# A change to a kernel

A Trainium2 kernel in Tile for eight cores. Each change is traced through the code before it is run; then its result is given, and at the end why.

## The inputs

From the reference program:

~~~python
D_MODEL = 1024
BATCH = 1
SEQ = 512
DEPTH = 1
N_META = 16
ATTN_HEADS = 4
ATTN_HEAD_DIM = 64
ATTN_VALUE_DIM = 2 * ATTN_HEAD_DIM
ATTN_WIDTH = ATTN_HEADS * ATTN_VALUE_DIM
CONV_WIDTH = D_MODEL - ATTN_WIDTH
CONV_K = 3
MIX_WIDTH = ATTN_WIDTH + CONV_WIDTH
IN_PROJ_WIDTH = 3 * ATTN_WIDTH + 3 * CONV_WIDTH
N_EXPERTS = 16
EC_CAPACITY_FACTOR = 2
D_FF_EXPERT = 2 * D_MODEL
ROPE_THETA = 10000.0
Q_BLOCK = 128
NORM_EPS = 1e-6
kernel_name = "hymba_diffattn_shortconv_ec_moe"
_drawn_inputs = setup_float32
def setup_float32(seed: int = 0) -> dict:
    key = jax.random.key(0)
    ks = jax.random.split(key, 20)
    f32 = jnp.float32
    nrm = lambda k, shape, s: jax.random.normal(k, shape, f32) * s
    gain = lambda k, shape: 1.0 + 0.02 * jax.random.normal(k, shape, f32)
    return {
        "x": nrm(ks[0], (BATCH, SEQ, D_MODEL), 1.0),
        "meta_tokens": nrm(ks[1], (N_META, D_MODEL), 1.0),
        "mix_norm_g": gain(ks[2], (DEPTH, D_MODEL)),
        "w_in": nrm(ks[3], (DEPTH, D_MODEL, IN_PROJ_WIDTH), D_MODEL ** -0.5),
        "conv_w": nrm(ks[4], (DEPTH, CONV_K, CONV_WIDTH), CONV_K ** -0.5),
        "lambda_q1": nrm(ks[5], (DEPTH, ATTN_HEAD_DIM), 0.1),
        "lambda_k1": nrm(ks[6], (DEPTH, ATTN_HEAD_DIM), 0.1),
        "lambda_q2": nrm(ks[7], (DEPTH, ATTN_HEAD_DIM), 0.1),
        "lambda_k2": nrm(ks[8], (DEPTH, ATTN_HEAD_DIM), 0.1),
        "attn_subln_g": gain(ks[9], (DEPTH, ATTN_VALUE_DIM)),
        "w_out": nrm(ks[10], (DEPTH, MIX_WIDTH, D_MODEL), MIX_WIDTH ** -0.5),
        "ffn_norm_g": gain(ks[11], (DEPTH, D_MODEL)),
        "w_router": nrm(ks[12], (DEPTH, D_MODEL, N_EXPERTS), D_MODEL ** -0.5),
        "w_gate": nrm(ks[13], (DEPTH, N_EXPERTS, D_MODEL, D_FF_EXPERT), D_MODEL ** -0.5),
        "w_up": nrm(ks[14], (DEPTH, N_EXPERTS, D_MODEL, D_FF_EXPERT), D_MODEL ** -0.5),
        "w_down": nrm(ks[15], (DEPTH, N_EXPERTS, D_FF_EXPERT, D_MODEL), D_FF_EXPERT ** -0.5),
        "final_norm_g": gain(ks[16], (D_MODEL,)),
    }
def setup_float32(seed=0):
    import zlib
    import numpy as np
    out = dict(_drawn_inputs(seed))
    spreads = {}
    factors = {'lambda_q1': 8.0,
     'lambda_k2': 2.9,
     'attn_subln_g': 5.13,
     'ffn_norm_g': 4.893,
     'final_norm_g': 2.848}
    for name, (base, spread) in spreads.items():
        noise = np.random.default_rng([zlib.crc32(name.encode()), seed]).standard_normal(out[name].shape)
        drawn = base * np.exp(spread * noise) if base else spread * noise
        out[name] = __import__('jax').numpy.asarray(drawn.astype(out[name].dtype))
    for name, factor in factors.items():
        out[name] = (out[name] * factor).astype(out[name].dtype)
    return out
def setup_inputs():
    return {k: jnp.asarray(v).astype(jnp.bfloat16) for k, v in setup_float32(0).items()}
~~~

## The kernel

This version passes the check below.

~~~python
import contextlib
import ml_dtypes
import numpy as np
import concourse.bass as bass
from concourse import mybir
from concourse.libnrt import PhysicalAddress, get_dma_mask_from_physical, logical_to_physical_core_id
BF = mybir.dt.bfloat16
F16 = mybir.dt.float16
F32 = mybir.dt.float32
ALU = mybir.AluOpType
ACT = mybir.ActivationFunctionType
AX = mybir.AxisListType
GROUPS = [list(range(8))]
L = 528
CAP = 66
OWN = 64
OT = 80
D = 1024
KT = 8
TILES = [(16, 128), (144, 128), (272, 128), (400, 128), (0, 16)]
HALVES = [(0, 272), (272, 256)]
TINY = 1.5e-38
RING = 14
def input_shard_spec():
    ax = ("core_a", "core_b", "hbm")
    return {
        "w_gate": (None, ax, None, None),
        "w_up": (None, ax, None, None),
        "w_down": (None, ax, None, None),
    }
def _tables():
    j = np.arange(32, dtype=np.float32)
    inv = np.float32(10000.0) ** (-(2.0 * j) / np.float32(64.0))
    ang = np.arange(L, dtype=np.float32)[None, :] * inv.astype(np.float32)[:, None]
    cos = np.cos(ang).astype(np.float32)
    sin = np.sin(ang).astype(np.float32)
    esel = np.zeros((8, 32, 2, 128), dtype=np.float32)
    for c in range(8):
        for q in range(2):
            for z in range(2):
                esel[c, 16 * z + 2 * c + q, q, :] = 1.0
    return np.stack([cos, sin], axis=1), esel
def kernel(tc, ins, outs):
    nc = tc.nc
    V, S, G, T, SP = nc.vector, nc.scalar, nc.gpsimd, nc.tensor, nc.sync
    out = outs[0]
    x = ins["x"][0]
    meta = ins["meta_tokens"]
    w_in = ins["w_in"][0]
    cossin, esel = _tables()
    bf = ml_dtypes.bfloat16
    cs_d = nc.inline_tensor(cossin, name="cossin_tab")
    esel_d = nc.inline_tensor(esel.astype(np.float16), name="esel_tab")
    def sync_dep(a, b):
        tc.add_manual_dep(
            a.ins, b.ins.name,
            mybir.DependencyInfo(mybir.DependencyClass.Sync, mybir.DependencyReason.DATA),
            reason="pace",
        )
    with contextlib.ExitStack() as es:
        cp = es.enter_context(tc.sbuf_pool(name="const", bufs=1))
        ring = es.enter_context(tc.sbuf_pool(name="ring", bufs=RING))
        sp = es.enter_context(tc.sbuf_pool(name="work", bufs=1))
        rp = es.enter_context(tc.sbuf_pool(name="rot", bufs=3))
        rq = es.enter_context(tc.sbuf_pool(name="rq", bufs=4))
        acs = contextlib.ExitStack()
        ps2 = acs.enter_context(tc.psum_pool(name="ps2", bufs=2))
        ps1 = acs.enter_context(tc.psum_pool(name="ps1", bufs=2))
        psa = acs.enter_context(tc.psum_pool(name="psa", bufs=1))
        def big(name, dt=F32, shape=(128, 2, 512)):
            return ps2.tile(list(shape), dt, name=name, tag="big")
        def acc(name, dt=F32, shape=(128, 2, 512)):
            return psa.tile(list(shape), dt, name=name, tag="acc")
        def small(name, shape, dt=F32):
            return ps1.tile(list(shape), dt, name=name, tag="small")
        class Slab:
            def __init__(self, pool, nbytes, name, tag):
                self.ap = pool.tile([128, nbytes // 4], F32, name=name, tag=tag)[:]
                self.pos = 0
            def take(self, shape, dt=F32):
                size = 4 if dt == F32 else 2
                n = int(np.prod(shape[1:])) * size
                w = self.ap[0:shape[0], self.pos // 4:(self.pos + n + 3) // 4]
                self.pos += (n + 3) // 4 * 4
                assert self.pos <= self.ap.shape[1] * 4, (self.pos, self.ap.shape)
                w = w if dt == F32 else w.bitcast(dt)
                w = w[:, 0:n // size]
                if len(shape) == 2:
                    return w
                lab = "abcd"[:len(shape) - 1]
                kw = {ch: v for ch, v in zip(lab, shape[1:])}
                return w.rearrange("p (" + " ".join(lab) + ") -> p " + " ".join(lab), **kw)
        def rtile(name, shape, dt=F32):
            return Slab(rq, 2112, name, "rq").take(shape, dt)
        def fslab(name):
            return Slab(ring, 8192, name, "ring")
        F0, F1, F2, F3, F4, F5, F6 = [fslab(f"F{i}") for i in range(7)]
        T1 = Slab(sp, 16896, "T1a", "T1")
        T2 = Slab(sp, 16384, "T2a", "T2")
        T3 = Slab(sp, 18432, "T3a", "T3")
        T4 = Slab(sp, 10560, "T4a", "T4")
        ms = contextlib.ExitStack()
        ET = mybir.EngineType
        ms.enter_context(tc.manual_schedule(engines={ET.PE, ET.Activation, ET.DVE, ET.Pool, ET.SP}))
        xown = sp.tile([128, KT, OT], BF, name="xown")
        xt = T3.take([128, 5, D], BF)
        wqk = F0.take([128, KT, 2, 64], BF)
        wv = F1.take([128, KT, 128], BF)
        wx = F3.take([128, KT, 3, 64], BF)
        csT = F0.take([128, 2, L])
        cosT, sinT = csT[:, 0, :], csT[:, 1, :]
        ident = cp.tile([128, 128], BF, name="ident")
        gmix = cp.tile([8, 128], BF, name="gmix")
        grow = cp.tile([32, 128], BF, name="grow")
        lamv = cp.tile([1, 4, 64], BF, name="lamv")
        eselT = cp.tile([32, 2, 128], F16, name="eselT")
        gfr = cp.tile([1, D], BF, name="gfr")
        onesr = cp.tile([1, OWN], BF, name="onesr")
        epsT = cp.tile([128, 512], BF, name="epsT")
        iotaT = cp.tile([128, CAP], BF, name="iotaT")
        warm = cp.tile([1, 8], F32, name="warm")
        ss = sp.tile([128, 5], F32, name="ss")
        dm = cp.tile([128, 512], BF, name="dm")
        G.memset(ident[:], 0.0)
        G.affine_select(ident[:], ident[:], [[-1, 128]], ALU.not_equal, 1.0, base=0, channel_multiplier=1)
        V.memset(dm[:], 0.0)
        V.memset(warm[:], 0.0)
        V.memset(ss[:], 1.0)
        V.memset(grow[:], 0.0)
        S.dma_start(out=gmix[:], in_=ins["mix_norm_g"].rearrange("o (k p) -> (o k) p", p=128))
        S.dma_start(out=xt[0:16, 4, :], in_=meta[:, :])
        S.activation(warm[:], warm[:], ACT.Exp)
        for i in range(4):
            SP.dma_start(out=xt[:, i, :], in_=x[128 * i:128 * i + 128, :])
        SP.dma_start(out=csT[0:32], in_=cs_d[:, :, :])
        wo_a = T3.take([128, 4, D], BF)
        wo_c = T2.take([128, 8, D], BF)
        wo = ins["w_out"][0]
        pid = nc.sync.partition_id()
        gid = nc.gpsimd.partition_id()
        def wcol(dst, off, n, mul):
            SP.dma_start(out=dst, in_=w_in[:, bass.ds(mul + off, n)].rearrange("(k p) f -> p k f", p=128))
        wcol(wqk[:, :, 0, :], 0, 64, pid * 64)
        wcol(wqk[:, :, 1, :], 512, 64, pid * 64)
        wcol(wv, 1024, 128, (pid // 2) * 128)
        for b in (2, 0, 1):
            wcol(wx[:, :, b, :], 1536 + 512 * b, 64, pid * 64)
        prev = [SP.dma_start(out=wo_a, in_=wo[0:512, :].rearrange("(h p) d -> p h d", p=128))]
        SP.dma_start(out=grow[17:20, 0:64], in_=ins["conv_w"][0][:, bass.ds(pid * 64, 64)])
        SP.dma_start(out=grow[8:16, :], in_=ins["ffn_norm_g"].rearrange("o (k p) -> (o k) p", p=128))
        SP.dma_start(out=grow[16:17, :], in_=ins["attn_subln_g"][:, :])
        prev.append(SP.dma_start(out=wo_c[0:64], in_=wo[512:1024, :].rearrange("(r p) d -> p r d", p=64)))
        gu = {}
        wdt = {}
        def paced(dst, src):
            d = SP.dma_start(out=dst, in_=src)
            depth = 4 if len(prev) < 2 + 4 * RING else 8
            if len(prev) > depth:
                sync_dep(d, prev[-depth])
            prev.append(d)
        extra = {}
        def load(j):
            e, w = divmod(j, 12)
            if j in (14, 16):
                tag = "T1" if j == 14 else "T3"
                extra[0] = Slab(sp, 16896 if j == 14 else 18432, f"W{j}", tag)
            t = extra[0] if 14 <= j < 18 else Slab(ring, 8192, f"W{j}", "ring")
            if w < 8:
                for nm in ("w_gate", "w_up"):
                    p = gu[nm, e, w] = t.take([128, KT, 256], BF)
                    for hf in range(2):
                        yield
                        paced(p[:, 4 * hf:4 * hf + 4, :],
                              ins[nm][0, e][512 * hf:512 * hf + 512, 256 * w:256 * w + 256].rearrange("(k p) f -> p k f", p=128))
            else:
                q = w - 8
                p = wdt[e, q] = t.take([128, 16, 256], BF)
                for c in range(4):
                    yield
                    paced(p[:, 4 * c:4 * c + 4, :],
                          ins["w_down"][0, e][512 * c:512 * c + 512, 256 * q:256 * q + 256].rearrange("(k p) d -> p k d", p=128))
        def stream():
            for j in range(24):
                yield from load(j)
            while True:
                yield
        pieces = stream()
        next(pieces)
        loaded = [0]
        def load_to(n):
            while loaded[0] < min(int(4 * n), 96):
                next(pieces)
                loaded[0] += 1
        wr16 = rtile("wr16", [16, 64, 16], BF)
        smalls = [
            (wr16, ins["w_router"][0].rearrange("(a p) e -> a p e", p=64)),
            *((lamv[:, i, :], ins[n][:, :]) for i, n in enumerate(("lambda_q1", "lambda_q2", "lambda_k1", "lambda_k2"))),
            (eselT[:], esel_d[bass.ds(pid, 1), :, :, :].rearrange("o p a b -> (o p) a b")),
            (gfr[:], ins["final_norm_g"][None, :]),
        ]
        for i, (dst, src) in enumerate(smalls):
            load_to((i + 2) / 2)
            SP.dma_start(out=dst, in_=src)
        load_to(RING - 7)
        def zero_bank(ap, m, n):
            T.matmul(ap, zz[:, 0:m], zz[:, 0:n], start=True, stop=False)
        zz = cp.tile([128, 400], BF, name="zz")
        neghalf = cp.tile([128, 8], F32, name="neghalf")
        onesf = cp.tile([128, 128], F32, name="onesf")
        onesb = cp.tile([128, 1], BF, name="onesb")
        Kc = cp.tile([128, 4], F32, name="Kc")
        identf = cp.tile([128, 128], F32, name="identf")
        identh = cp.tile([128, 128], F16, name="identh")
        G.memset(neghalf[:], -0.5)
        G.memset(onesb[:], 1.0)
        for i in range(4):
            G.memset(Kc[:, i:i + 1], 511.0 - 128.0 * i)
        V.memset(zz[:], 0.0)
        V.memset(onesr[:], 1.0)
        epsb = cp.tile([128, 1], F32, name="epsb")
        V.memset(epsb[:], 1e-6 / 0.64)
        V.memset(onesf[:], 1.0)
        wqh = F1.take([128, KT, 128], F16)
        wql = F1.take([128, KT, 128], F16)
        qhi = F1.take([128, L], F16)
        wvh = F2.take([128, KT, 128], F16)
        wvl = F2.take([128, KT, 128], F16)
        qlo = F2.take([128, L], BF)
        ksh = F2.take([128, L], F16)
        klsh = F2.take([128, L], BF)
        R2 = F3.take([64, L])
        vh = F3.take([128, 5, 129], F16)
        vl = F3.take([128, 5, 128], F16)
        up = F4.take([64, L + 2])
        ccs = F4.take([64, L])
        cv = F4.take([64, L])
        chl = F4.take([128, 8, OT], F16)
        osb = F5.take([OT, 8, 128])
        Rb = F5.take([128, L])
        wch = F6.take([128, KT, 128], F16)
        wcl = F6.take([128, KT, 128], F16)
        wcc = F6.take([128, KT, 128], F16)
        G.memset(up, 0.0)
        G.memset(ksh, 0.0)
        G.memset(klsh, 0.0)
        G.memset(klsh[32:33, :], 256.0)
        G.memset(vh, 1.0)
        def dummy(t, n, w=512):
            for _ in range(n):
                T.matmul(t[:, 0, 0:w], dm[:, 0:128], dm[:, 0:w], start=True, stop=True)
        dacc = acc("dacc")
        dummy(dacc, 6)
        junk = rtile("junk", [128, D], BF)
        xT = T1.take([128, KT, L], BF)
        rstd = sp.tile([128, 5], F32, name="rstd")
        gm = cp.tile([128, KT], F32, name="gm")
        g1 = cp.tile([128, KT], F32, name="g1")
        g2 = cp.tile([128, KT], F32, name="g2")
        gsplit = [
            lambda: V.tensor_scalar(g2[:], gm[:], 2097153.0, None, op0=ALU.mult),
            lambda: V.tensor_tensor(g1[:], g2[:], gm[:], op=ALU.subtract),
            lambda: V.tensor_tensor(g1[:], g2[:], g1[:], op=ALU.subtract),
            lambda: V.tensor_tensor(g2[:], gm[:], g1[:], op=ALU.subtract),
        ]
        def row_rstd(c):
            G.tensor_scalar(rstd[:, c], ss[:, c], 1.0 / D, 1e-6, op0=ALU.mult, op1=ALU.add)
            G.tensor_tensor(rstd[:, c], rstd[:, c], neghalf[:, c], op=ALU.pow)
        def table_rows(t):
            for n in (32, 64):
                G.tensor_copy(t[n:2 * n], t[0:n])
        gps = big("gps", BF, (128, 8))
        for i in (0, 1, 2, 4, 3):
            t0, n = TILES[i]
            tp = small("tp", [128, KT, 128], BF)
            for k in range(KT):
                T.transpose(tp[:, k, 0:n], xt[:n, i, 128 * k:128 * k + 128], ident[:n, :n])
            if i == 0:
                T.transpose(gps[:, 0:8], gmix[:, :], ident[0:8, 0:8])
            V.tensor_copy(xT[:, :, t0:t0 + n], tp[:, :, 0:n])
            if i == 0:
                V.tensor_copy(gm[:], gps[:, 0:8])
            else:
                gsplit.pop(0)()
            S.activation(junk[:n, :], xt[:n, i, :], ACT.Square, accum_out=ss[:n, i:i + 1])
            dummy(dacc, (0, 1, 1, 4, 1)[i])
        row_rstd(slice(0, 3))
        table_rows(cosT)
        row_rstd(slice(3, 5))
        table_rows(sinT)
        def compare_tables():
            G.iota(iotaT[:], [[1, CAP]], base=0, channel_multiplier=0, allow_small_or_imprecise_dtypes=True)
            G.memset(epsT[:], TINY)
            G.affine_select(epsT[:, 0:128], epsT[:, 0:128], [[1, 128]], ALU.is_gt, 0.0, base=0, channel_multiplier=-1)
            for i in (1, 2, 3):
                e3 = epsT[:, 128 * i:128 * i + 128].rearrange("p (a b) -> p a b", b=16)
                G.affine_select(e3, e3, [[16, 8], [0, 16]], ALU.is_ge, 0.0, base=15, channel_multiplier=-1)
        def qk_split(k):
            src = wqk[:, k].rearrange("p t (h j) -> p t h j", h=2)
            V.tensor_scalar(wqh[:, k].rearrange("p (h t j) -> p t h j", h=2, t=2), src, g1[:, k:k + 1], None, op0=ALU.mult)
            S.activation(wql[:, k].rearrange("p (h t j) -> p t h j", h=2, t=2), src, ACT.Copy, scale=g2[:, k:k + 1])
        for k in range(KT):
            qk_split(k)
        V.tensor_copy(identf[:], ident[:])
        def proj1(dst, hb, w, first, last):
            h0, hn_ = HALVES[hb]
            for k in range(KT):
                T.matmul(dst(hb), w[:, k, :], xT[:, k, h0:h0 + hn_], start=(first and k == 0), stop=(last and k == KT - 1))
        Rps = big("Rps")
        qkp = big("qkp")
        qkd = lambda hb: qkp[:, hb, 0:HALVES[hb][1]]
        proj1(qkd, 0, wqh, True, False)
        proj1(qkd, 1, wqh, True, False)
        for i in (4, 0, 1, 2, 3):
            t0, n = TILES[i]
            hb, c0 = (0, t0) if t0 < 272 else (1, t0 - 272)
            T.matmul(Rps[:, hb, c0:c0 + n], rstd[:n, i:i + 1].to_broadcast([n, 128]), identf[:n, :n], start=True, stop=True)
        proj1(qkd, 0, wql, False, True)
        proj1(qkd, 1, wql, False, True)
        for k in range(KT):
            V.tensor_scalar(wvh[:, k], wv[:, k], g1[:, k:k + 1], None, op0=ALU.mult)
        for k in range(KT):
            V.tensor_scalar(wvl[:, k], wv[:, k], g2[:, k:k + 1], None, op0=ALU.mult)
        V.tensor_copy(identh[:], ident[:])
        cosR, sinR = cosT, sinT
        for hb, (h0, hn_) in enumerate(HALVES):
            hs = slice(h0, h0 + hn_)
            S.copy(Rb[:, hs], Rps[:, hb, 0:hn_])
            G.tensor_tensor(sinR[:, hs], Rb[:, hs], sinT[:, hs], op=ALU.mult)
            V.tensor_tensor(cosR[:, hs], Rps[:, hb, 0:hn_], cosT[:, hs], op=ALU.mult)
        rt = [F5.take([128, 272]), rtile("rt", [128, 272])]
        rt2 = [F0.take([128, 272]), F6.take([128, 272])]
        for k in range(KT):
            S.activation(wcc[:, k, 64:128], wx[:, k, 2, :], ACT.Copy, scale=g2[:, k:k + 1])
        for hb, (h0, hn_) in enumerate(HALVES):
            hs = slice(h0, h0 + hn_)
            t1, t2 = rt[hb], rt2[hb]
            V.tensor_tensor(t1[:, 0:hn_], qkp[:, hb, 0:hn_], cosR[:, hs], op=ALU.mult)
            V.scalar_tensor_tensor(t2[0:64, 0:hn_], qkp[64:128, hb, 0:hn_], -1.0, sinR[0:64, hs], op0=ALU.mult, op1=ALU.mult)
            V.tensor_tensor(t2[64:128, 0:hn_], qkp[0:64, hb, 0:hn_], sinR[64:128, hs], op=ALU.mult)
            V.tensor_tensor(t1[:, 0:hn_], t1[:, 0:hn_], t2[:, 0:hn_], op=ALU.add)
            S.copy(qhi[:, hs], t1[:, 0:hn_])
            for b in (0, 64):
                S.copy(ksh[b:b + 32, hs], t1[b + 32:b + 64, 0:hn_])
        for k in range(KT):
            V.tensor_scalar(wcc[:, k, 0:64], wx[:, k, 2, :], g1[:, k:k + 1], None, op0=ALU.mult)
        G.tensor_tensor(wcl, wx[:, :, 0:2, :].rearrange("p k b f -> p k (b f)"), g2[:].unsqueeze(2).to_broadcast([128, KT, 128]), op=ALU.mult)
        compare_tables()
        vps = acc("vps", shape=(128, 8, 128))
        vsl = (0, 1, 4, 5, 6)
        mx = sp.tile([128, 5], BF, name="mx")
        def vproj(i):
            t0, n = TILES[i]
            m = 0
            for w in (wvh, wvl):
                for k in range(KT):
                    T.matmul(vps[:n, vsl[i], :], xT[:, k, t0:t0 + n], w[:, k, :], start=(m == 0), stop=(m == 15))
                    m += 1
        def maxpass(i):
            t0, n = TILES[i]
            sps = big("sps")
            for hv in range(2):
                T.matmul(sps[:n, hv, 0:264], qhi[:, t0:t0 + n], ksh[:, 264 * hv:264 * hv + 264], start=True, stop=True)
            V.reduce_max(mx[:n, i:i + 1], sps[:n, :, 0:264], axis=AX.XY)
        for i in range(4):
            vproj(i)
        maxpass(0)
        maxpass(1)
        vproj(4)
        for i, (t0, n) in enumerate(TILES):
            S.activation(vh[:n, i, 0:128], vps[:n, vsl[i], :], ACT.Copy, scale=rstd[:n, i:i + 1])
        for k in range(KT):
            V.tensor_scalar(wch[:, k], wx[:, k, 0:2, :].rearrange("p b f -> p (b f)"), g1[:, k:k + 1], None, op0=ALU.mult)
        ccps = [small(f"ccp{hb}", [128, 272]) for hb in range(2)]
        ccd = lambda hb: ccps[hb][:, 0:HALVES[hb][1]]
        proj1(ccd, 0, wcc, True, True)
        maxpass(2)
        proj1(ccd, 1, wcc, True, True)
        for i, (t0, n) in enumerate(TILES):
            V.scalar_tensor_tensor(vl[:n, i, :], vps[:n, vsl[i], :], rstd[:n, i:i + 1], vh[:n, i, 0:128], op0=ALU.mult, op1=ALU.subtract)
        maxpass(3)
        maxpass(4)
        xbp = acc("xbp")
        xbd = lambda hb: xbp[:, hb, 0:HALVES[hb][1]]
        proj1(xbd, 0, wch, True, False)
        for hb, (h0, hn_) in enumerate(HALVES):
            hs = slice(h0, h0 + hn_)
            V.tensor_tensor(qlo[:, hs], rt[hb][:, 0:hn_], qhi[:, hs], op=ALU.subtract)
            for b in (0, 64):
                G.tensor_copy(klsh[b:b + 32, hs], qlo[b + 32:b + 64, hs])
        G.tensor_tensor(R2, Rb[0:64, :], Rb[0:64, :], op=ALU.mult)
        proj1(xbd, 0, wcl, False, True)
        mrow = big("mrow")
        for i, (t0, n) in enumerate(TILES):
            hb, c0 = (0, t0) if t0 < 272 else (1, t0 - 272)
            T.matmul(mrow[0:1, hb, c0:c0 + n], mx[:n, i:i + 1], ident[:n, :n], start=True, stop=True)
        for hb, (h0, hn_) in enumerate(HALVES):
            V.tensor_scalar(qhi[32:33, h0:h0 + hn_], mrow[0:1, hb, 0:hn_], -1.0 / 256, None, op0=ALU.mult)
        proj1(xbd, 1, wch, True, False)
        for hb, (h0, hn_) in enumerate(HALVES):
            hs = slice(h0, h0 + hn_)
            S.copy(cv[:, hs], ccps[hb][64:128, 0:hn_])
        G.tensor_copy(xown[:, :, 0:64], xT[:, :, bass.ds(gid * 64 + 16, 64)])
        G.tensor_copy(xown[:, :, 64:80], xT[:, :, 0:16])
        ph = T4.take([128, 5, L], F16)
        pl = T4.take([128, 5, L], F16)
        def oac(i):
            return oA[:, i, :] if i < 3 else oB[:] if i == 3 else o4
        def scores(i):
            t0, n = TILES[i]
            sps = big("sps")
            for hv in range(2):
                cs = slice(264 * hv, 264 * hv + 264)
                T.matmul(sps[:n, hv, 0:264], ksh[:, t0:t0 + n], qlo[:, cs], start=True, stop=False)
                T.matmul(sps[:n, hv, 0:264], ksh[:, t0:t0 + n], qhi[:, cs], start=False, stop=False)
                T.matmul(sps[:n, hv, 0:264], klsh[:, t0:t0 + n], qhi[:, cs], start=False, stop=True)
            pfs[i] = rtile("pf", [128, L])
            two = lambda t: t.rearrange("p (a b) -> p a b", a=2)
            S.activation(two(ph[:n, i, :]), sps[:n, :, 0:264], ACT.Exp, scale=0.125)
            S.activation(two(pfs[i])[:n], sps[:n, :, 0:264], ACT.Exp, scale=0.125)
        pfs = {}
        def pl_sub(i):
            n = TILES[i][1]
            V.tensor_tensor(pl[:n, i, :], pfs[i][:n, :], ph[:n, i, :], op=ALU.subtract)
        def pv_part(i, qi, last=False):
            t0, n = TILES[i]
            q0, qn = TILES[qi]
            o = oac(qi)
            qs = slice(q0, q0 + qn)
            if not last:
                T.matmul(o[:qn], ph[:n, i, qs], vh[:n, i, :], start=False, stop=False)
                T.matmul(o[:qn, 0:128], ph[:n, i, qs], vl[:n, i, :], start=False, stop=False)
            else:
                T.matmul(o[:qn], pl[:n, i, qs], vh[:n, i, :], start=False, stop=(i == 4 and qi in (2, 3, 4)))
        def pv(i):
            for grp in ((0, 1, 2), (3,)) if i == 4 else ((0, 1, 2, 3),):
                for last in (False, True):
                    for qi in grp:
                        pv_part(i, qi, last)
        def cc_evac(hb):
            h0, hn_ = HALVES[hb]
            hs = slice(h0, h0 + hn_)
            V.tensor_tensor(ccs[:, hs], ccps[hb][0:64, 0:hn_], cv[:, hs], op=ALU.add)
            G.tensor_tensor(ccs[:, hs], ccs[:, hs], R2[:, hs], op=ALU.mult)
        def u_evac(hb):
            h0, hn_ = HALVES[hb]
            hs = slice(h0, h0 + hn_)
            V.tensor_tensor(up[:, 1 + h0:1 + h0 + hn_], xbp[0:64, hb, 0:hn_], ccs[:, hs], op=ALU.mult)
        cc_evac(0)
        cc_evac(1)
        scores(0)
        proj1(xbd, 1, wcl, False, True)
        gps2 = small("gps2", [128, 32], BF)
        T.transpose(gps2[:, 0:32], grow[:, :], ident[0:32, 0:32])
        gcol = cp.tile([128, 32], F32, name="gcol")
        V.tensor_copy(gcol[:], gps2[:, 0:32])
        u_evac(0)
        u_evac(1)
        pl_sub(0)
        scores(1)
        oA = small("oA", [128, 3, 129])
        oB = small("oB", [128, 129])
        zero_bank(oA[:].rearrange("p a b -> p (a b)"), 128, 387)
        zero_bank(oB[:], 128, 129)
        pv(0)
        V.tensor_scalar(cv, up[:, 0:L], gcol[0:64, 17:18], None, op0=ALU.mult)
        V.scalar_tensor_tensor(cv, up[:, 1:L + 1], gcol[0:64, 18:19], cv, op0=ALU.mult, op1=ALU.add)
        pl_sub(1)
        scores(2)
        V.scalar_tensor_tensor(cv, up[:, 2:L + 2], gcol[0:64, 19:20], cv, op0=ALU.mult, op1=ALU.add)
        V.tensor_tensor(cv, cv, Rb[0:64, :], op=ALU.mult)
        pv(1)
        wrg = cp.tile([128, KT, 16], F32, name="wrg")
        lprod = cp.tile([1, 2, 64], F32, name="lprod")
        G.tensor_tensor(lprod[:], lamv[:, 0:2, :], lamv[:, 2:4, :], op=ALU.mult)
        for b in range(2):
            G.tensor_copy(wo_c[64:128, 4 * b:4 * b + 4], wo_c[0:64, 4 * b:4 * b + 4])
        lsum = cp.tile([1, 2], F32, name="lsum")
        V.reduce_sum(lsum[:], lprod[:], axis=AX.X)
        lexp = cp.tile([1, 2], F32, name="lexp")
        S.activation(lexp[:], lsum[:], ACT.Exp)
        nlam1 = cp.tile([1, 1], F32, name="nlam1")
        nlam = cp.tile([OT, 1], F32, name="nlam")
        pl_sub(2)
        scores(3)
        for hb, (h0, hn_) in enumerate(HALVES):
            hs = slice(h0, h0 + hn_)
            V.tensor_tensor(ccs[:, hs], xbp[64:128, hb, 0:hn_], cv[:, hs], op=ALU.mult)
        cvx = ccs[:, 16:L].rearrange("p (a b) -> p a b", a=8)
        cvm = ccs[:, 0:16].unsqueeze(1).to_broadcast([64, 8, 16])
        S.copy(chl[0:64, :, 0:64], cvx)
        S.copy(chl[0:64, :, 64:80], cvm)
        V.scalar_tensor_tensor(nlam1[:], lexp[:, 1:2], -0.2, lexp[:, 0:1], op0=ALU.add, op1=ALU.subtract)
        pv(2)
        pl_sub(3)
        scores(4)
        V.tensor_tensor(chl[64:128, :, 0:64], cvx, chl[0:64, :, 0:64], op=ALU.subtract)
        V.tensor_tensor(chl[64:128, :, 64:80], cvm, chl[0:64, :, 64:80], op=ALU.subtract)
        pl_sub(4)
        pv(3)
        o4 = acc("o4", F32, (16, 129))[:]
        zero_bank(o4, 16, 129)
        for i in range(5):
            for last in (False, True):
                pv_part(i, 4, last)
        pv(4)
        T1 = Slab(sp, 16896, "T1b", "T1")
        orx = T1.take([OT, 8, 128])
        crx = T1.take([128, 8, OT], F16)
        rc = sp.tile([128, 5], F32, name="rc")
        om = Slab(rq, 2112, "om", "rq").take([OT, 128])
        with tc.collective(replica_groups=GROUPS, shared_outs=[crx, orx], sems=3) as cc:
            i1 = cc.remote_dma_broadcast_einops(crx, chl, remote_sem=cc.sems[0], rearrange="R p S f -> S p R f")
            cc.wait_inc(cc.sems[0], i1, acquire=[crx])
            osv = osb[0:64].rearrange("p (i h) v -> p i h v", h=2)
            V.reciprocal(rc[0:16, 4:5], o4[0:16, 128:129])
            S.activation(om[64:80], o4[0:16, 0:128], ACT.Copy, scale=rc[0:16, 4:5])
            V.reciprocal(rc[:, 0:3], oA[:, :, 128])
            def o_evac(h):
                hs = slice(64 * h, 64 * h + 64)
                V.tensor_tensor(osv[:, 0:3, h, :], oA[hs, :, 0:128], rc[hs, 0:3].unsqueeze(2).to_broadcast([64, 3, 128]), op=ALU.mult)
            o_evac(0)
            V.reciprocal(rc[:, 3:4], oB[:, 128:129])
            o_evac(1)
            for h in range(2):
                hs = slice(64 * h, 64 * h + 64)
                S.activation(osv[:, 3, h, :], oB[hs, 0:128], ACT.Copy, scale=rc[hs, 3:4])
            i3 = cc.remote_dma_broadcast_einops(orx[64:80], om[64:80], remote_sem=cc.sems[2], repeat="R p f -> S p R f")
            i2 = cc.remote_dma_broadcast_einops(orx[0:64], osb[0:64], remote_sem=cc.sems[1], rearrange="R p S f -> S p R f")
            cc.wait_inc(cc.sems[2], i3, acquire=[orx[64:80]])
            cc.wait_inc(cc.sems[1], i2, acquire=[orx[0:64]])
        S.activation(warm[:], warm[:], ACT.Sqrt)
        load_to(RING)
        hps = [big(f"hps{b}", F32, (128, 4 * OT)) for b in range(2)]
        hpv = lambda dc: hps[dc // 4][:, OT * (dc % 4):OT * (dc % 4) + OT]
        for b in range(2):
            T.matmul(hps[b][:], ident[:], xown[:, 4 * b:4 * b + 4, :].rearrange("p a f -> p (a f)"), start=True, stop=False)
        for dc in range(KT):
            ds = slice(128 * dc, 128 * dc + 128)
            for r in range(8):
                T.matmul(hpv(dc), wo_c[:, r, ds], crx[:, r, :], start=False, stop=False)
        lw = acc("lw")
        lps = lw[0:OT, 0, 256:257]
        T.matmul(lps, onesf[0:1, 0:OT], nlam1[:], start=True, stop=True)
        V.tensor_copy(nlam[:], lps)
        dbig = lw[:, 1:2, :]
        dummy(dbig, 5)
        wrp = lw[:, 0, 0:128].rearrange("p (e k) -> p e k", e=16)
        def router_rows(es):
            for e in es:
                for h in range(2):
                    T.matmul(wrp[64 * h:64 * h + 64, e, :], wr16[:, :, e], ident[0:16, h:16:2], start=True, stop=True)
        router_rows(range(12))
        od = T1.take([OT, 4, 128])
        oh = T1.take([128, 4, OT], F16)
        ol = T1.take([128, 4, OT], F16)
        ov = orx.rearrange("p (h i) v -> p h i v", i=2)
        oss = sp.tile([OT, 4], F32, name="oss")
        junk2 = rtile("junk2", [128, D], BF)
        hnF = Slab(sp, 16384, "T2b", "T2").take([128, 4, D], F16)
        oneh = rtile("oneh", [128, 2, 4, CAP], F16)
        for a in (0, 2):
            V.scalar_tensor_tensor(od[:, a:a + 2], ov[:, a:a + 2, 1, :], nlam[:, 0:1], ov[:, a:a + 2, 0, :], op0=ALU.mult, op1=ALU.add)
            for h in (a, a + 1):
                if a == 0:
                    S.activation(junk2[:OT, 128 * h:128 * h + 128], od[:, h, :], ACT.Square, accum_out=oss[:, h:h + 1])
                else:
                    V.scalar_tensor_tensor(junk2[:OT, 128 * h:128 * h + 128], od[:, h, :], 1.0, od[:, h, :], op0=ALU.mult, op1=ALU.mult, accum_out=oss[:, h:h + 1])
        S.activation(oss[:], oss[:], ACT.Sqrt, scale=1.0 / 128 / 0.64, bias=epsb[:OT, 0:1])
        V.reciprocal(oss[:], oss[:])
        otps = {}
        for a in (0, 2):
            V.tensor_scalar(od[:, a], od[:, a], oss[:, a:a + 1], None, op0=ALU.mult)
            S.activation(od[:, a + 1], od[:, a + 1], ACT.Copy, scale=oss[:, a + 1:a + 2])
            otp = otps[a] = small("otp", [128, 2, OT])
            for h in range(2):
                T.transpose(otp[:, h, :], od[:, a + h, :], identf[:OT, :OT])
        dummy(dbig, 1)
        router_rows(range(12, 16))
        for a in (0, 2):
            otp = otps[a]
            S.activation(oh[:, a:a + 2], otp[:], ACT.Copy, scale=gcol[:, 16:17])
            V.scalar_tensor_tensor(ol[:, a:a + 2], otp[:], gcol[:, 16:17], oh[:, a:a + 2], op0=ALU.mult, op1=ALU.subtract)
            for dc in range(KT):
                ds = slice(128 * dc, 128 * dc + 128)
                for w in (oh, ol):
                    for h in (a, a + 1):
                        T.matmul(hpv(dc), wo_a[:, h, ds], w[:, h, :], start=False, stop=(w is ol and h == 3 and dc in (3, 7)))
        afl = sp.tile([32, L], F16, name="afl")
        afx = afl[:, 16:L].rearrange("q (g r p) -> q g r p", g=4, r=8)
        e2 = contextlib.ExitStack()
        cc = e2.enter_context(tc.collective(replica_groups=GROUPS, shared_outs=[afx, hnF], sems=2))
        V.tensor_tensor(wrg[:].rearrange("p k e -> p e k"), wrp, gcol[:, 8:16].unsqueeze(1).to_broadcast([128, 16, KT]), op=ALU.mult)
        h2T = sp.tile([128, KT, OT], F32, name="h2T")
        h2q = T1.take([128, KT, OT])
        lg = small("lg", [OT, 32])
        ssp = small("ssp", [OT, 32])
        S.activation(warm[:], warm[:], ACT.Exp)
        for b in range(2):
            v = hps[b][:].rearrange("p (a f) -> p a f", f=OT)
            V.tensor_copy(h2T[:, 4 * b:4 * b + 4, :], v)
            S.activation(h2q[:, 4 * b:4 * b + 4, :], v, ACT.Square)
        h2s = sp.tile([128, 2, OT], F32, name="h2s")
        lmx = sp.tile([OT, 1], F32, name="lmx")
        lgm = sp.tile([OT, 16], F32, name="lgm")
        for b in range(2):
            V.reduce_sum(h2s[:, b, :], h2q[:, 4 * b:4 * b + 4, :].rearrange("p a f -> p f a"), axis=AX.X)
        dummy(dbig, 1)
        for dc in range(KT):
            T.matmul(lg[:, 0:16], h2T[:, dc, :], wrg[:, dc, :], start=(dc == 0), stop=(dc == KT - 1))
        for b in range(2):
            T.matmul(ssp[:, 0:1], h2s[:, b, :], onesf[:, 0:1], start=(b == 0), stop=(b == 1))
        V.reduce_max(lmx[:], lg[:, 0:16], axis=AX.X)
        htp = big("htp")
        for dc in range(KT):
            T.transpose(htp[:OWN, dc // 4, 128 * (dc % 4):128 * (dc % 4) + 128], h2T[:, dc, 0:OWN], identf[:])
        dbig = acc("dbig2")
        dummy(dbig, 4)
        hr = sp.tile([OT, 1], F32, name="hr")
        V.tensor_scalar(hr[:], ssp[:, 0:1], 1.0 / D, 1e-6, op0=ALU.mult, op1=ALU.add)
        G.tensor_tensor(hr[:], hr[:], neghalf[:OT, 0:1], op=ALU.pow)
        V.tensor_scalar(lgm[:], lg[:, 0:16], lmx[:, 0:1], None, op0=ALU.subtract)
        aex = sp.tile([OT, 16], F32, name="aex")
        asum = sp.tile([OT, 1], F32, name="asum")
        S.activation(aex[:], lgm[:], ACT.Exp, scale=hr[:], accum_out=asum[:])
        arc = sp.tile([OT, 1], F32, name="arc")
        V.reciprocal(arc[:], asum[:])
        arcs = sp.tile([OT, 1], F32, name="arcs")
        a2 = sp.tile([OT, 2, 16], F16, name="a2")
        V.tensor_scalar(arcs[:], arc[:], 1024.0, None, op0=ALU.mult)
        V.tensor_scalar(a2[:, 0, :], aex[:], arc[:, 0:1], 1024.0, op0=ALU.mult, op1=ALU.mult)
        V.scalar_tensor_tensor(a2[:, 1, :], aex[:], arcs[:, 0:1], a2[:, 0, :], op0=ALU.mult, op1=ALU.subtract)
        afp = small("afp", [32, OT], F16)
        T.transpose(afp[:], a2[:].rearrange("p a b -> p (a b)"), identh[:OT, :OT])
        afT = sp.tile([32, OWN], F16, name="afT")
        V.tensor_copy(afT[:], afp[:, 0:OWN])
        V.tensor_copy(afl[:, 0:16], afp[:, OWN:OT])
        gf = sp.tile([OWN, D], BF, name="gf")
        gfp = big("gfp")
        for b in range(2):
            T.matmul(gfp[:OWN, b, :], onesr[:], gfr[:, 512 * b:512 * b + 512], start=True, stop=True)
            V.tensor_copy(gf[:, 512 * b:512 * b + 512], gfp[:OWN, b, :])
        load_to(18)
        hn = rtile("hn", [OWN, D], F16)
        for b in range(2):
            S.activation(hn[:, 512 * b:512 * b + 512], htp[:OWN, b, :], ACT.Copy, scale=hr[:OWN])
        h2N = sp.tile([OWN, D], F32, name="h2N")
        S.copy(h2N[:], htp[:OWN].rearrange("p a b -> p (a b)"))
        S.activation(warm[:], warm[:], ACT.Silu)
        xg = []
        def gather(e, gps_):
            for dc in range(KT):
                for g in range(4):
                    T.matmul(
                        gps_[dc // 4][:, CAP * (dc % 4):CAP * (dc % 4) + CAP], hnF[:, g, 128 * dc:128 * dc + 128],
                        oneh[:, e, g, :], start=(g == 0), stop=(g == 3),
                    )
        def gather_evac(e, gps_):
            xge = sp.tile([128, KT, CAP], BF, name=f"xg{e}")
            for b in range(2):
                V.tensor_tensor(
                    xge[:, 4 * b:4 * b + 4, :], gps_[b].rearrange("p (a f) -> p a f", a=4),
                    gcol[:, 8 + 4 * b:12 + 4 * b].unsqueeze(2).to_broadcast([128, 4, CAP]), op=ALU.mult,
                )
            xg.append(xge)
        hTs = []
        one = small
        def gate_up(e, fb):
            gp = one("gup", [128, 4, CAP])
            for q, nm in enumerate(("w_gate", "w_up")):
                for c in range(2):
                    for k in range(KT):
                        T.matmul(gp[:, 2 * q + c, :], gu[nm, e, fb][:, k, 128 * c:128 * c + 128], xg[e][:, k, :], start=(k == 0), stop=(k == KT - 1))
            sg = rp.tile([128, 2, CAP], F32, name="sg")
            S.activation(sg[:], gp[:, 0:2, :], ACT.Silu)
            V.tensor_tensor(hTs[e][:, 2 * fb:2 * fb + 2, :], gp[:, 2:4, :], sg[:], op=ALU.mult)
        DM = (4, 2, 2, 1, 0, 2, 2)
        with e2:
            i1 = cc.remote_dma_broadcast_einops(afx, afT[:], remote_sem=cc.sems[0], repeat="R q (g p) -> S q g R p", sizes={"g": 4})
            i2 = cc.remote_dma_broadcast_einops(hnF, hn, remote_sem=cc.sems[1], repeat="R (g p) f -> S (R p) g f", sizes={"g": 4})
            cc.wait_inc(cc.sems[0], i1, acquire=[afx])
            cc.wait_inc(cc.sems[1], i2, acquire=[hnF])
            rkt = acc("rkt")
            dacc2 = rkt[:, 1:2, :]
            dummy(dacc2, DM[0])
            cps = small("cps", [128, 40])
            cpa = cps[:, 0:8].rearrange("p (i j) -> p i j", j=2)
            for i in range(4):
                T.matmul(cpa[:, i, :], afl[:, 16 + 128 * i:144 + 128 * i], eselT[:, :, 0], start=True, stop=True)
            for j in range(2):
                T.matmul(cps[:, 8 + 16 * j:24 + 16 * j], eselT[:, j, :], afl[:, 0:16], start=True, stop=True)
            rpss = [big("rps0", F32, (128, 512)), small("rps1", [128, 512])]
            for j in range(2):
                T.matmul(rpss[j][:], eselT[:, j, :], afl[:, 16:L], start=True, stop=True)
            acm = sp.tile([128, 40], F32, name="acm")
            V.tensor_copy(acm[:], cps[:])
            acol = acm[:, 0:8].rearrange("p (i j) -> p i j", j=2)
            mcm = rtile("mcm", [128, 2, 4, 17])
            for j in range(2):
                G.tensor_copy(mcm[:, j, :, 16], Kc[:])
            kcm = sp.tile([128, 2, 4], F32, name="kcm")
            for j in range(2):
                for i in range(4):
                    G.tensor_scalar(mcm[:, j, i, 0:16], acm[:, 8 + 16 * j:24 + 16 * j], acol[:, i, j:j + 1], None, op0=ALU.is_ge)
            cmp_ = Slab(sp, 10560, "T4b", "T4").take([128, 2, 4, 512], BF)
            rs = sp.tile([128, 2, 4], F32, name="rs")
            rsh = sp.tile([128, 2, 4], F16, name="rsh")
            rkb = sp.tile([128, 2, 4], BF, name="rkb")
            def rank_cmp(j, i):
                w = 512 - 128 * i
                V.scalar_tensor_tensor(
                    cmp_[:, j, i, 0:w], rpss[j][:, 128 * i:512], acol[:, i, j:j + 1], epsT[:, 0:w],
                    op0=ALU.subtract, op1=ALU.is_lt, accum_out=rs[:, j, i:i + 1],
                )
            def rank_add(j, i):
                for g in range(i + 1, 4):
                    c0 = 128 * (g - i)
                    T.matmul(rkps[j][:, g:g + 1], cmp_[:, j, i, c0:c0 + 128], onesb[:], start=False, stop=False)
            def rank_sum(j):
                T.matmul(rkps[j], identh[:], rsh[:, j, :], start=False, stop=True)
                V.tensor_copy(rkb[:, j, :], rkps[j])
                V.tensor_tensor(
                    oneh[:, j], iotaT[:, 0:CAP].unsqueeze(1).to_broadcast([128, 4, CAP]),
                    rkb[:, j, :].unsqueeze(2).to_broadcast([128, 4, CAP]), op=ALU.is_equal,
                )
            rkps = [rkt[:, 0, 4 * j:4 * j + 4] for j in range(2)]
            zero_bank(rkps[0], 128, 4)
            xg0p = [big(f"xg0p{b}", F32, (128, 4 * CAP))[:] for b in range(2)]
            dummy(dacc2, DM[1])
            for i in range(4):
                rank_cmp(0, i)
                rank_add(0, i)
                if i < 3:
                    dummy(dacc2, DM[2 + i])
            V.reduce_sum(kcm[:, 0], mcm[:, 0], axis=AX.X)
            V.tensor_tensor(rsh[:, 0, :], kcm[:, 0], rs[:, 0, :], op=ALU.subtract)
            rank_sum(0)
            dummy(dacc2, DM[5])
            gather(0, xg0p)
            for i in range(3):
                rank_cmp(1, i)
            dummy(dacc2, DM[6])
            gather_evac(0, xg0p)
            rank_cmp(1, 3)
            V.reduce_sum(kcm[:, 1], mcm[:, 1], axis=AX.X)
            V.tensor_tensor(rsh[:, 1, :], kcm[:, 1], rs[:, 1, :], op=ALU.subtract)
            hTs.append(rtile("hT0", [128, 16, CAP], BF))
            gate_up(0, 0)
            gate_up(0, 1)
            zero_bank(rkps[1], 128, 4)
            for i in range(3):
                rank_add(1, i)
            rank_sum(1)
        acs.close()
        psm = es.enter_context(tc.psum_pool(name="psm", bufs=2))
        psn = es.enter_context(tc.psum_pool(name="psn", bufs=1))
        def bank(tag, shape, dt=F32, name=None):
            return psn.tile(list(shape), dt, name=name or tag, tag=tag)
        def one(name, shape, dt=F32):
            return psm.tile(list(shape), dt, name=name, tag="one")
        T4 = Slab(sp, 10560, "T4c", "T4")
        sT = T4.take([128, 2, 4, 128], F16)
        yS = [T4.take([128, D], BF) for _ in range(2)]
        jk = T4.take([OWN, 512], BF)
        jk2 = T4.take([OWN, 256], BF)
        rslab = Slab(ring, 8192, "rv", "ring")
        cslab = Slab(ring, 8192, "cs", "ring")
        sc = cslab.take([128, 2, 4, CAP], F16)
        E = cslab.take([128, 4, 128], BF)
        T3 = Slab(sp, 18432, "T3h", "T3")
        hA = T3.take([OWN, 512])
        hG = T3.take([OWN, D])
        cq = sp.tile([OWN, 4], F32, name="cq")
        c3 = sp.tile([OWN, 1], F32, name="c3")
        V.memset(cq[:, 3:4], 1e-6)
        cols = sp.tile([OWN, 1], F32, name="cols")
        fr = sp.tile([OWN, 1], F32, name="fr")
        for j in range(2):
            G.tensor_tensor(sc[:, j], oneh[:, j], acol[:, :, j].unsqueeze(2).to_broadcast([128, 4, CAP]), op=ALU.mult)
        G.memset(E, 0.0)
        eye = sp.tile([128, 16], F32, name="eye")
        V.reduce_sum(eye[:], ident[:].rearrange("q (r p) -> q p r", p=16), axis=AX.X)
        for g in range(4):
            G.tensor_copy(E[:, g, 16 * g:16 * g + 16], eye[:])
        yTs = {}
        G.memset(sT[64:128], 0.0)
        for t in yS:
            G.memset(t[64:128, :], 0.0)
        def down(e, q, mid=None):
            yT = yTs[e, q] = rp.tile([128, 2, CAP], BF, name="yT")
            ytp = one("ytp", [128, 2, CAP])
            for dc in range(2):
                if dc == 1 and mid:
                    mid()
                for fc in range(16):
                    T.matmul(ytp[:, dc, :], wdt[e, q][:, fc, 128 * dc:128 * dc + 128], hTs[e][:, fc, :], start=(fc == 0), stop=(fc == 15))
            V.tensor_copy(yT[:], ytp[:])
        def rows(e, q):
            ytr = bank("ytr", (CAP, 256), BF)
            for dc in range(2):
                T.transpose(ytr[:, 128 * dc:128 * dc + 128], yTs[e, q][:, dc, :], ident[:])
            V.tensor_copy(yS[e][0:CAP, 256 * q:256 * q + 256], ytr[:])
        rv = {}
        ct = {}
        def scatter(q, e, gs=range(4)):
            n = 1 if q == 3 else 2
            for g in gs:
                if e == 0 and g % n == 0:
                    tag = (("ctA", "ctB"), ("ctC", "cm2"), ("cm01", "one"), ("ctC", "cm2", "cm01", "one"))[q][g // n]
                    t = one(f"ct{q}", [128, n, 256]) if tag == "one" else bank(tag, (128, n, 256), F32, f"ct{q}")
                    ct.setdefault(q, []).append(t)
                T.matmul(
                    ct[q][g // n][:, g % n, :], sT[:, e, g, :], yS[e][:, 256 * q:256 * q + 256],
                    start=(e == 0 and g % n == 0), stop=(e == 1 and g % n == n - 1),
                )
        def evac_a(q):
            V.tensor_scalar(csb[q][:, 0:2, :], ct[q][0][:], 1.0 / 1024, None, op0=ALU.mult)
        def send(q):
            cs = csb[q]
            def put(g0, g1, sem):
                i1 = cc.remote_dma_broadcast_einops(rv[q][:, g0:g1], cs[:, g0:g1], remote_sem=cc.sems[sem], rearrange="R (S p) g f -> S (R p) g f")
                cc.wait_inc(cc.sems[sem], i1, acquire=[rv[q][:, g0:g1]])
            if q < 3:
                S.activation(cs[:, 2:4, :], ct[q][1][:], ACT.Copy, scale=1.0 / 1024)
                put(0, 4, q)
            else:
                for g in (0, 2):
                    V.tensor_scalar(cs[:, g, :], ct[q][g][:, 0, :], 1.0 / 1024, None, op0=ALU.mult)
                    S.activation(cs[:, g + 1, :], ct[q][g + 1][:, 0, :], ACT.Copy, scale=1.0 / 1024)
                    put(g, g + 2, 3 + g // 2)
        cm, cmt = {}, {}
        def reduce_bank(q, t):
            cmt[q] = t[:]
            cm[q] = t[0:OWN]
        def reduce(q):
            for g in range(4):
                T.matmul(cmt[q], E[:, g, :], rv[q][:, g, :], start=(g == 0 and q < 2), stop=(g == 3))
        def preload(q, t):
            reduce_bank(q, t)
            zero_bank(t[:], 128, 256)
            S.copy(cm[q], h2N[:, 256 * q:256 * q + 256])
        def free(n):
            load_to(RING + 6 + max(0, n - 2))
        xg1p = [bank(f"ct{b}", (128, 4 * CAP)) for b in "AB"]
        for fb in range(2, 4):
            gate_up(0, fb)
        gather(1, [t[:] for t in xg1p])
        gather_evac(1, [t[:] for t in xg1p])
        for q in range(4):
            rv[q] = rslab.take([128, 4, 256], BF)
        csb = [s.take([128, 4, 256], BF) for s in (cslab, cslab, T3, T3)]
        fall = Slab(sp, 16384, "T2c", "T2").take([OWN, 8, D], BF)
        G.memset(fall, 0.0)
        with tc.collective(replica_groups=GROUPS, shared_outs=[*rv.values(), fall], sems=9) as cc:
            for fb in range(4, 8):
                gate_up(0, fb)
                free(fb + 1)
            for q in range(4):
                down(0, q, (lambda: rows(0, q - 1)) if q else None)
                free(9 + q)
            hTs.append(rtile("hT1", [128, 16, CAP], BF))
            for fb in range(8):
                gate_up(1, fb)
                free(13 + fb)
                if fb == 0:
                    rows(0, 3)
            stp = [bank(f"ct{b}", (CAP, 4, 128), F16) for b in "AB"]
            for j in range(2):
                for g in range(4):
                    T.transpose(stp[j][:, g, :], sc[:, j, g, :], identh[:])
                (V.tensor_copy, S.copy)[j](sT[0:CAP, j], stp[j][:])
            S.activation(warm[:], warm[:], ACT.Sqrt)
            def finish(q):
                qs = slice(256 * q, 256 * q + 256)
                if q < 2:
                    V.tensor_tensor(hA[:, qs], cm[q], h2N[:, qs], op=ALU.add)
                if q == 1:
                    V.scalar_tensor_tensor(jk2, hA[:, qs], 1.0 / 1024, hA[:, qs], op0=ALU.mult, op1=ALU.mult, accum_out=cq[:, 1:2])
                else:
                    S.activation(jk[:, 256 * (q // 2):256 * (q // 2) + 256], cm[q] if q else hA[:, qs], ACT.Square, scale=1.0 / 32, accum_out=c3[:] if q == 3 else cq[:, q:q + 1])
                if q >= 2:
                    V.tensor_tensor(hG[:, qs], cm[q], gf[:, qs], op=ALU.mult)
                if q == 2:
                    V.reduce_sum(cols[:], cq[:], axis=AX.X)
            down(1, 0)
            scatter(0, 0)
            scatter(1, 0)
            down(1, 1, lambda: rows(1, 0))
            scatter(0, 1)
            rows(1, 1)
            evac_a(0)
            send(0)
            scatter(2, 0)
            scatter(1, 1)
            evac_a(1)
            send(1)
            down(1, 2)
            y3 = [bank(t, (CAP, 128), F32, f"y3{t}") for t in ("ctA", "ctB")]
            def last(c):
                for fc in range(4 * c, 4 * c + 4):
                    for h in range(2):
                        T.matmul(y3[h][:], hTs[1][:, fc, :], wdt[1, 3][:, fc, 128 * h:128 * h + 128], start=(fc == 0), stop=(fc == 15))
            last(0)
            rows(1, 2)
            last(1)
            preload(3, bank("ytr", (128, 256), F32, "cmq3"))
            scatter(2, 1)
            evac_a(2)
            send(2)
            last(2)
            last(3)
            V.tensor_copy(yS[1][0:CAP, 768:896], y3[0][:])
            S.copy(yS[1][0:CAP, 896:1024], y3[1][:])
            scatter(3, 0)
            scatter(3, 1)
            send(3)
            preload(2, bank("ctA", (128, 256), F32, "cmq2"))
            for q in range(4):
                if q < 2:
                    reduce_bank(q, one("cmq0", [128, 256]) if q == 0 else bank("ctB", (128, 256), F32, "cmq1"))
                reduce(q)
                finish(q)
                if q < 2:
                    qs = slice(256 * q, 256 * q + 256)
                    G.tensor_tensor(hG[:, qs], hA[:, qs], gf[:, qs], op=ALU.mult)
            S.activation(fr[:], c3[:], ACT.Sqrt, bias=cols[:, 0:1])
            V.reciprocal(fr[:], fr[:])
            fo = rtile("fo", [OWN, D], BF)
            o2 = out[0].rearrange("(r p) d -> p r d", p=OWN)
            S.activation(fo[:, 0:384], hG[:, 0:384], ACT.Copy, scale=fr[:, 0:1])
            for cs in (slice(768, D), slice(384, 768)):
                V.tensor_scalar(fo[:, cs], hG[:, cs], fr[:, 0:1], None, op0=ALU.mult)
            q3, rest = slice(768, D), slice(0, 768)
            parts = (slice(0, 3), slice(4, 7), slice(3, 8, 4))
            part_of = {r: i for i, rs in enumerate(parts) for r in range(8)[rs]}
            for arm in tc.SwitchCoreId([ET.Pool], n=256):
                rank = arm.logical % 8
                first = arm.logical - rank
                dst = logical_to_physical_core_id(first, arm.node_id_4, trn_type="TRN2")
                pa = PhysicalAddress.from_phys(dst)
                legal = get_dma_mask_from_physical(arm.pa.phys, dst)
                senders = [logical_to_physical_core_id(first + r, arm.node_id_4, trn_type="TRN2") for r in range(8)]
                incs = [get_dma_mask_from_physical(p, dst).bit_count() for p in senders]
                for cols, sem in ((q3, 5), (rest, 6 + part_of[rank])):
                    cc.remote_dma(
                        fall[:, rank, cols], fo[:, cols], remote_sem=cc.sems[sem], pid=pa.pnc, routing_id=pa.rid,
                        dma_engine_mask=legal,
                    )
                if rank == 0:
                    cc.wait_inc(cc.sems[5], sum(incs), acquire=[fall[:, :, q3]])
                    for i, rs in enumerate(parts):
                        cc.wait_inc(cc.sems[6 + i], sum(incs[rs]), acquire=[fall[:, rs, rest]])
        ms.close()
        with tc.If(pid == 0):
            SP.dma_start(out=o2[:, 0, :], in_=fo[:])
            SP.dma_start(out=o2[:, 1:8, q3], in_=fall[:, 1:8, q3])
            for rs in (slice(1, 3), *parts[1:]):
                SP.dma_start(out=o2[:, rs, rest], in_=fall[:, rs, rest])
~~~

## The check

Each version is built for the chip and then run in the instruction-level simulator with its race detector on. The run must end, and the outputs must be finite and agree with the reference within bounds. A version can fail by a data race, a semaphore race, a deadlock, NaN or inf, wrong values, a read of memory that it has not written, or a refusal by the build. The simulator fills memory that was never written with NaN and refuses most reads of bytes that still belong to an earlier tile. Tile gives a tile its slot at its first write; tiles of one tag take their slots in the order in which the code first writes them, while other ready work may be reordered; a deadlock over slots is found when the kernel is built.

## Change 1, to the kernel above

~~~diff
--- before.py
+++ after.py
@@ -132,7 +132,7 @@
         S.activation(warm[:], warm[:], ACT.Exp)
         for i in range(4):
             SP.dma_start(out=xt[:, i, :], in_=x[128 * i:128 * i + 128, :])
-        SP.dma_start(out=csT[0:32], in_=cs_d[:, :, :])
+        SP.dma_start(out=csT[0:32, :, 0:49], in_=cs_d[:, :, 0:49])
         wo_a = T3.take([128, 4, D], BF)
         wo_c = T2.take([128, 8, D], BF)
         wo = ins["w_out"][0]
~~~

### Trace

1. The diff has one hunk. The load of the rotary table into `csT[0:32]` shrinks from all of `cs_d[:, :, :]`, shape [32, 2, 528], to columns 0 to 48 of both planes. It touches the F0 slab (tag "ring", 8192 bytes) through `csT`, on partitions 0 to 31. No semaphore, pool, tag or PSUM bank is altered.

2. Legality of the new operands. Destination `csT[0:32, :, 0:49]` has partitions in dim 0, a plane step of 528 elements and 49 contiguous F32 values, or 196 bytes per run. The source is the [32, 2, 528] table sliced the same way. Shapes match at [32, 2, 49], F32 to F32, so no cast. The Trainium skill allows a plain SP load with strided outer dims; 32 partitions give k = 16. There are 64 runs, far below 65,535 descriptors per engine. The build has no reason here to refuse it.

3. Layout of F0. `wqk = F0.take([128, KT, 2, 64], BF)` uses 8*2*64*2 = 2048 bytes, so `csT` begins at byte 2048 and takes 2*528*4 = 4224 bytes, ending at 6272. `rt2[0] = F0.take([128, 272])` adds 1088, ending at 7360. Does anything else write bytes 2048 to 6272 before the reads? The takes are sequential and disjoint, and F0 is the first tile of its ring slot, so no earlier tile lies under it. The `wcol(wqk...)` loads write only bytes 0 to 2047.

4. Writers of `csT` columns 49 to 527. The printed lines naming `csT`, `cosT`, `sinT`, `cosR` and `sinR` are: the load; `table_rows(cosT)` and `table_rows(sinT)`; `cosR, sinR = cosT, sinT`; and the in-place multiplies. No memset covers them: ahead of the first read the Pool memsets name `up`, `ksh`, `klsh`, `vh`, `ident`, `neghalf`, `onesb` and `Kc`, while V's name `dm`, `warm`, `ss`, `grow`, `zz`, `onesr`, `epsb` and `onesf`. Columns 49 to 527 on partitions 0 to 31 therefore have no writer ahead of the first read.

5. First reader. `table_rows(cosT)` runs `G.tensor_copy(t[n:2 * n], t[0:n])` with n = 32 first. It reads partitions 0 to 31 of plane 0, all 528 columns: 49 written, 479 unwritten. Then n = 64 copies partitions 0 to 63 to 64 to 127. `sinT` follows the same way. Does a narrower view limit the read? `cosT, sinT = csT[:, 0, :], csT[:, 1, :]` keeps the full L = 528, so it does not.

6. Could the unread columns be harmless to the result? For hb 0, `hs` is 0 to 272: `V.tensor_tensor(cosR[:, hs], Rps[:, hb, 0:hn_], cosT[:, hs], op=ALU.mult)` consumes 49 good and 223 bad columns. For hb 1, `hs` is 272 to 528 and all 256 are bad. Then `t1` feeds `qhi`, `ksh`, `qlo`, and the scores of every key past position 48. With memory filled by NaN, attention would be poisoned throughout, so nothing shields the outputs.

7. Is the form of failure a NaN or the unwritten read? The fill value is NaN, so the bytes copied by Pool are NaN. The check lists a read of memory that it has not written as its own failure, and also says NaN fails. The simulator refuses most reads of bytes that still belong to an earlier tile, and it fills memory that was never written with NaN. F0 is the first occupant of its slot, so the refusal for an earlier tile's bytes does not apply. The failure is thus reached at the Pool copy of `cosT` as NaN read from unwritten memory: root cause an uninitialised read, symptom NaN in the copy's input and output.

8. Ordering side effects. The load is still the one writer that `table_rows` depends on; overlap of the tile region keeps a wait on its completion. The following `wcol` loads on SP are unchanged, and later paced loads count through `prev`, which never held this DMA. No race, and no added wait that could stall.

9. Could the tile framework refuse at build a read only partly written? Such a rule is not shown; the read region overlaps a written one, and the F0 tile has writers. The verdict rests on the simulator's run.

10. Forecast: the build should go through, no deadlock or race arises, and the run meets unwritten columns 49 to 527 of the table at the first `table_rows(cosT)` copy, certain on every schedule. Two labels compete for that one event: a read of never-written memory, and NaN on the way. Because never-written SBUF is represented by NaN, and detection comes through that value appearing in the copy, NaN ranks first, with the unwritten-read label close behind. Finite wrong values are excluded by step 6.

Verdict before the run: it produces NaN or inf (chance of passing: 2 in 100).

### Result

The version read memory that it had not written, or went out of bounds.

~~~text
concourse.bass_interp.WorkerFailure: Worker process crashed during simulation: 1 (exit code 1), 2 (exit code 1), 3 (exit code 1), 4 (exit code 1), 5 (exit code 1), 6 (exit code 1), 7 (exit code 1), 8 (exit code 1)
Worker 1 raised RuntimeError: Attempt to read data for sbuf tensor F0_118 (id: 6) accessed memory that's partially uninitialized
(The other workers' errors are in this exception's `raised`, and on stderr.)
~~~

## Why change 1 failed

Another version passed the same check. Against the failing version:

~~~diff
--- before.py
+++ after.py
@@ -132,7 +132,7 @@
         S.activation(warm[:], warm[:], ACT.Exp)
         for i in range(4):
             SP.dma_start(out=xt[:, i, :], in_=x[128 * i:128 * i + 128, :])
-        SP.dma_start(out=csT[0:32, :, 0:49], in_=cs_d[:, :, 0:49])
+        SP.dma_start(out=csT[0:32], in_=cs_d[:, :, :])
         wo_a = T3.take([128, 4, D], BF)
         wo_c = T2.take([128, 8, D], BF)
         wo = ins["w_out"][0]
@@ -550,6 +550,7 @@
                 for h in range(2):
                     T.matmul(wrp[64 * h:64 * h + 64, e, :], wr16[:, :, e], ident[0:16, h:16:2], start=True, stop=True)
         router_rows(range(12))
+        dummy(dbig, 2)
         od = T1.take([OT, 4, 128])
         oh = T1.take([128, 4, OT], F16)
         ol = T1.take([128, 4, OT], F16)
~~~

The load `csT[0:32, :, 0:49]` fills 49 of the 528 columns in each of the two planes, on partitions 0 to 31. That leaves 479 columns per plane without a writer: no memset or other printed line writes them earlier. `cosT, sinT = csT[:, 0, :], csT[:, 1, :]` keeps full width. The helper line `G.tensor_copy(t[n:2 * n], t[0:n])`, first run for `table_rows(cosT)` with n = 32, therefore reads 49 written and 479 unwritten columns. The message names F0_118, the slab holding `wqk`, `csT` and `rt2[0]`, as "partially uninitialized", but names no instruction. The code leaves that Pool copy as the first such reader: `wqk` is loaded in full, `rt2[0]` is written before it is read, and the multiplies that read `cosT` use all 128 partitions and so need the copied rows first.

The rule comes from the message: the simulator refuses the read itself, before any NaN result has to appear. The first hunk restores `csT[0:32]` from `cs_d[:, :, :]`, so every byte that the copy reads has a writer. The second hunk only adds two dummy matmuls into `dbig`, which touch no byte of F0, and the kernel before change 1 passed without them. The repair cures the fault rather than silencing the check. A chip would be harmed (not run): the code supplies no cosine or sine past position 48, so whatever bytes lay there would rotate queries and keys.

The trace in hindsight. The forecast was not right: it reached the true cause but predicted a NaN, while the run refused the read. Step 5 decided the cause, with 49 columns written and 479 not. Step 7 is false where it says "The failure is thus reached at the Pool copy of `cosT` as NaN", and step 10 where "detection comes through that value appearing in the copy": the message reports a read of partially uninitialized memory. Both rested on a guess about how the checker detects it. Step 9's doubt is settled: the build accepted the read of a partly written region, since the failure came during simulation. Step 4's list of the lines that name these views leaves out the rotary multiplies into `t1` and `t2`; they only read the views, so its finding of no other writer stands. The sums in steps 2, 3 and 6 recount correctly: 64 runs, slab ends at 2048, 6272 and 7360 bytes, and 223 bad columns in the first half.

To carry over. When a change narrows a load into an SBUF tile, compare the written columns with the full width of its first reader; in this simulator most reads that touch unwritten bytes are refused at the read, even if part of the tile is written.
